# mLSTM mixer: order of the decode-sample norm and the last head's norm on the Vector, Pool and Tensor engines

A Trainium2 kernel in raw Bass, reviewed for correctness before it was run.

## The reference

~~~python
import math
import jax, jax.numpy as jnp
from jax import lax
import numpy as np
D_MODEL = 1024
BATCH = 1
SEQ = 512
DEPTH = 2
DEC_BATCH = 8
DEC_SEQ = 1
PAST_LEN = 4096
PAGE_SIZE = 128
N_MIXERS = 2
N_ML = (DEPTH + 1) // 2
N_GD = DEPTH // 2
N_MEM = 256
D_FF = 2816
FFN_RES = 0.5
EPS = 1e-6
ML_HEADS = 4
ML_DV = D_MODEL // ML_HEADS
ML_DQK = ML_DV // 2
ML_CHUNK = 64
ML_PROJ = 2 * ML_HEADS * ML_DQK + 2 * D_MODEL + 2 * ML_HEADS
GD_HEADS = 8
GD_DK = 128
GD_DV = D_MODEL // GD_HEADS
GD_CONV = 4
GD_CHUNK = 64
GD_QKV = 2 * GD_HEADS * GD_DK + GD_HEADS * GD_DV
GD_PROJ = GD_QKV + GD_HEADS * GD_DV + 2 * GD_HEADS
XA_HEADS = 4
XA_DH = D_MODEL // XA_HEADS
kernel_name = 'hybrid_mlstm_gdn_macaron_memory_step'
def rms_norm(x, g):
    xf = x.astype(jnp.float32)
    y = xf * lax.rsqrt(jnp.mean(xf * xf, axis=-1, keepdims=True) + EPS)
    return (y * g.astype(jnp.float32)).astype(x.dtype)
def head_rms(x, g):
    y = x * lax.rsqrt(jnp.mean(x * x, axis=-1, keepdims=True) + EPS)
    return y * g.astype(jnp.float32)
def l2_normalize(x):
    return x * lax.rsqrt(jnp.sum(x * x, axis=-1, keepdims=True) + EPS)
def swiglu(h, w_gate, w_up, w_down):
    return (jax.nn.silu(h @ w_gate) * (h @ w_up)) @ w_down
def pad_time(a, pad, value):
    if pad == 0:
        return a
    widths = [(0, 0)] * a.ndim
    widths[1] = (0, pad)
    return jnp.pad(a, widths, constant_values=value)
def chunk_layout(length, chunk):
    c = min(chunk, length)
    n_chunks = -(-length // c)
    return c, n_chunks, n_chunks * c - length
def to_chunks(a, n_chunks, c):
    b = a.shape[0]
    return jnp.moveaxis(a.reshape((b, n_chunks, c) + a.shape[2:]), 1, 0)
def from_chunks(a, length):
    n_chunks, b, c = a.shape[:3]
    return jnp.moveaxis(a, 0, 1).reshape((b, n_chunks * c) + a.shape[3:])[:, :length]
def mlstm_chunked(q, k, v, i_pre, log_f, C0, n0, m0):
    length = q.shape[1]
    c, n_chunks, pad = chunk_layout(length, ML_CHUNK)
    xs = (pad_time(q, pad, 0.0), pad_time(k, pad, 0.0), pad_time(v, pad, 0.0),
          pad_time(i_pre, pad, -jnp.inf), pad_time(log_f, pad, 0.0))
    xs = tuple(to_chunks(a, n_chunks, c) for a in xs)
    incl = jnp.tril(jnp.ones((c, c), dtype=bool))
    def step(carry, inp):
        C, nv, m = carry
        qc, kc, vc, ic, fc = [jnp.moveaxis(a, 2, 1) for a in inp]
        b = jnp.cumsum(fc, axis=-1)
        a_inter = b + m[..., None]
        dmat = jnp.where(incl, b[..., :, None] - b[..., None, :] + ic[..., None, :], -jnp.inf)
        m_t = jnp.maximum(a_inter, jnp.max(dmat, axis=-1))
        w_inter = jnp.exp(a_inter - m_t)
        s_qk = jnp.einsum('bhtd,bhsd->bhts', qc, kc) * jnp.exp(dmat - m_t[..., None])
        num = w_inter[..., None] * jnp.einsum('bhtd,bhde->bhte', qc, C) + jnp.einsum('bhts,bhse->bhte', s_qk, vc)
        den = w_inter * jnp.einsum('bhtd,bhd->bht', qc, nv) + jnp.sum(s_qk, axis=-1)
        h = num / jnp.maximum(jnp.abs(den), jnp.exp(-m_t))[..., None]
        m_new = m_t[..., -1]
        w_k = jnp.exp(b[..., -1:] - b + ic - m_new[..., None])
        carry_decay = jnp.exp(b[..., -1] + m - m_new)
        C_new = carry_decay[..., None, None] * C + jnp.einsum('bhs,bhsd,bhse->bhde', w_k, kc, vc)
        n_new = carry_decay[..., None] * nv + jnp.einsum('bhs,bhsd->bhd', w_k, kc)
        return (C_new, n_new, m_new), jnp.moveaxis(h, 1, 2)
    (C, nv, m), hs = lax.scan(step, (C0, n0, m0), xs)
    return from_chunks(hs, length), C, nv, m
def gdn_chunked(q, k, v, beta, log_g, S0):
    length = q.shape[1]
    c, n_chunks, pad = chunk_layout(length, GD_CHUNK)
    xs = tuple(to_chunks(pad_time(a, pad, 0.0), n_chunks, c) for a in (q, k, v, beta, log_g))
    incl = jnp.tril(jnp.ones((c, c), dtype=bool))
    strict = jnp.tril(jnp.ones((c, c), dtype=bool), -1)
    eye = jnp.eye(c, dtype=jnp.float32)
    def step(S, inp):
        qc, kc, vc, bc, gc = [jnp.moveaxis(a, 2, 1) for a in inp]
        gam = jnp.cumsum(gc, axis=-1)
        decay = jnp.exp(jnp.where(incl, gam[..., :, None] - gam[..., None, :], -jnp.inf))
        kk = jnp.einsum('bhtd,bhsd->bhts', kc, kc)
        a_mat = jnp.where(strict, bc[..., :, None] * kk * decay, 0.0) + eye
        u = lax.linalg.triangular_solve(a_mat, bc[..., None] * vc, left_side=True, lower=True, unit_diagonal=True)
        w = lax.linalg.triangular_solve(a_mat, (bc * jnp.exp(gam))[..., None] * kc,
                                        left_side=True, lower=True, unit_diagonal=True)
        u = u - jnp.einsum('bhtd,bhde->bhte', w, S)
        qk = jnp.einsum('bhtd,bhsd->bhts', qc, kc) * decay
        o = jnp.einsum('bhtd,bhde->bhte', qc * jnp.exp(gam)[..., None], S) + jnp.einsum('bhts,bhse->bhte', qk, u)
        g_last = gam[..., -1]
        k_dec = kc * jnp.exp(g_last[..., None] - gam)[..., None]
        S_new = jnp.exp(g_last)[..., None, None] * S + jnp.einsum('bhsd,bhse->bhde', k_dec, u)
        return S_new, jnp.moveaxis(o, 1, 2)
    S, os_ = lax.scan(step, S0, xs)
    return from_chunks(os_, length), S
def mlstm_mixer(h, w_in, b_i, b_f, g_head, w_out, C0, n0, m0):
    bsz, length, _ = h.shape
    f32 = jnp.float32
    hq = ML_HEADS * ML_DQK
    p = h @ w_in
    q, k, v, o, ig, fg = jnp.split(
        p, [hq, 2 * hq, 2 * hq + D_MODEL, 2 * hq + 2 * D_MODEL, 2 * hq + 2 * D_MODEL + ML_HEADS], axis=-1)
    q = q.astype(f32).reshape(bsz, length, ML_HEADS, ML_DQK)
    k = k.astype(f32).reshape(bsz, length, ML_HEADS, ML_DQK) * ML_DQK ** -0.5
    v = v.astype(f32).reshape(bsz, length, ML_HEADS, ML_DV)
    i_pre = ig.astype(f32) + b_i.astype(f32)
    log_f = jax.nn.log_sigmoid(fg.astype(f32) + b_f.astype(f32))
    hh, C, n, m = mlstm_chunked(q, k, v, i_pre, log_f, C0.astype(f32), n0.astype(f32), m0.astype(f32))
    hh = head_rms(hh, g_head.reshape(ML_HEADS, ML_DV)).reshape(bsz, length, D_MODEL)
    out = (hh * jax.nn.sigmoid(o.astype(f32))).astype(h.dtype)
    return out @ w_out, C, n, m
def gdn_mixer(h, conv_prev, w_in, conv_w, a_log, dt_bias, g_out, w_out, S0):
    bsz, length, _ = h.shape
    f32 = jnp.float32
    p = h @ w_in
    qkv, z, b_pre, a_pre = jnp.split(p, [GD_QKV, GD_QKV + D_MODEL, GD_QKV + D_MODEL + GD_HEADS], axis=-1)
    ext = jnp.concatenate([conv_prev.astype(qkv.dtype), qkv], axis=1)
    conv = ext[:, 0:length] * conv_w[0]
    for j in range(1, GD_CONV):
        conv = conv + ext[:, j:j + length] * conv_w[j]
    conv = jax.nn.silu(conv).astype(f32)
    new_conv = ext[:, length:]
    q, k, v = jnp.split(conv, [GD_HEADS * GD_DK, 2 * GD_HEADS * GD_DK], axis=-1)
    q = l2_normalize(q.reshape(bsz, length, GD_HEADS, GD_DK)) * GD_DK ** -0.5
    k = l2_normalize(k.reshape(bsz, length, GD_HEADS, GD_DK))
    v = v.reshape(bsz, length, GD_HEADS, GD_DV)
    beta = jax.nn.sigmoid(b_pre.astype(f32))
    log_g = -jnp.exp(a_log.astype(f32)) * jax.nn.softplus(a_pre.astype(f32) + dt_bias.astype(f32))
    o, S = gdn_chunked(q, k, v, beta, log_g, S0.astype(f32))
    o = head_rms(o, g_out) * jax.nn.silu(z.astype(f32).reshape(bsz, length, GD_HEADS, GD_DV))
    return o.reshape(bsz, length, D_MODEL).astype(h.dtype) @ w_out, S, new_conv
def mem_kv(mem, g_mem, w_k, w_v):
    bsz = mem.shape[0]
    m = rms_norm(mem, g_mem)
    k = (m @ w_k).reshape(bsz, N_MEM, XA_HEADS, XA_DH)
    v = (m @ w_v).reshape(bsz, N_MEM, XA_HEADS, XA_DH)
    return k, v
def cross_attend(h, k, v, w_q, w_o):
    bsz, length, _ = h.shape
    q = (h @ w_q).reshape(bsz, length, XA_HEADS, XA_DH)
    s = jnp.einsum('blhd,bmhd->bhlm', q, k.astype(q.dtype)).astype(jnp.float32) * XA_DH ** -0.5
    p = jax.nn.softmax(s, axis=-1).astype(h.dtype)
    o = jnp.einsum('bhlm,bmhd->blhd', p, v.astype(h.dtype)).reshape(bsz, length, D_MODEL)
    return o @ w_o
def _trunk(x, mem_k, mem_v, ml_C, ml_n, ml_m, gd_S, gd_conv, P):
    new_C, new_n, new_m, new_S, new_conv = [], [], [], [], []
    for layer in range(DEPTH):
        j = layer // N_MIXERS
        x = x + FFN_RES * swiglu(rms_norm(x, P['g_ffn1'][layer]), P['ffn1_w_gate'][layer],
                                 P['ffn1_w_up'][layer], P['ffn1_w_down'][layer])
        h = rms_norm(x, P['g_mix'][layer])
        if layer % N_MIXERS == 0:
            y, C, n, m = mlstm_mixer(h, P['ml_w_in'][j], P['ml_b_i'][j], P['ml_b_f'][j], P['ml_g_head'][j],
                                     P['ml_w_out'][j], ml_C[j], ml_n[j], ml_m[j])
            new_C.append(C)
            new_n.append(n)
            new_m.append(m)
        else:
            y, S, cv = gdn_mixer(h, gd_conv[j], P['gd_w_in'][j], P['gd_conv_w'][j], P['gd_a_log'][j],
                                 P['gd_dt_bias'][j], P['gd_g_out'][j], P['gd_w_out'][j], gd_S[j])
            new_S.append(S)
            new_conv.append(cv)
        x = x + y
        x = x + cross_attend(rms_norm(x, P['g_xattn'][layer]), mem_k[layer], mem_v[layer],
                             P['xa_w_q'][layer], P['xa_w_o'][layer])
        x = x + FFN_RES * swiglu(rms_norm(x, P['g_ffn2'][layer]), P['ffn2_w_gate'][layer],
                                 P['ffn2_w_up'][layer], P['ffn2_w_down'][layer])
    y = rms_norm(x, P['g_final'])
    return y, jnp.stack(new_C), jnp.stack(new_n), jnp.stack(new_m), jnp.stack(new_S), jnp.stack(new_conv)
def setup_inputs(seed: int = 0) -> dict:
    key = jax.random.key(seed)
    ks = iter(jax.random.split(key, 48))
    def nrm(shape, scale):
        return jax.random.normal(next(ks), shape, jnp.float32) * scale
    def unif(shape, lo, hi):
        return jax.random.uniform(next(ks), shape, jnp.float32, lo, hi)
    def gain(shape):
        return 1.0 + nrm(shape, 0.02)
    D = D_MODEL
    s_d = D ** -0.5
    s_ff = D_FF ** -0.5
    dt = jnp.exp(unif((N_GD, GD_HEADS), math.log(1e-3), math.log(1e-1)))
    return {
        'x_prompt': nrm((BATCH, SEQ, D), 1.0),
        'x_sample': nrm((DEC_BATCH, DEC_SEQ, D), 1.0),
        'mem_prompt': nrm((BATCH, N_MEM, D), 1.0),
        'cache_mem_k': nrm((DEPTH, DEC_BATCH, N_MEM, XA_HEADS, XA_DH), 1.0),
        'cache_mem_v': nrm((DEPTH, DEC_BATCH, N_MEM, XA_HEADS, XA_DH), 1.0),
        'state_mlstm_C': nrm((N_ML, DEC_BATCH, ML_HEADS, ML_DQK, ML_DV), 0.1),
        'state_mlstm_n': nrm((N_ML, DEC_BATCH, ML_HEADS, ML_DQK), 0.1),
        'state_mlstm_m': nrm((N_ML, DEC_BATCH, ML_HEADS), 1.0),
        'state_gdn_S': nrm((N_GD, DEC_BATCH, GD_HEADS, GD_DK, GD_DV), 0.1),
        'state_gdn_conv': nrm((N_GD, DEC_BATCH, GD_CONV - 1, GD_QKV), 1.0),
        'g_ffn1': gain((DEPTH, D)),
        'ffn1_w_gate': nrm((DEPTH, D, D_FF), s_d),
        'ffn1_w_up': nrm((DEPTH, D, D_FF), s_d),
        'ffn1_w_down': nrm((DEPTH, D_FF, D), s_ff),
        'g_mix': gain((DEPTH, D)),
        'ml_w_in': nrm((N_ML, D, ML_PROJ), s_d),
        'ml_b_i': -2.0 + nrm((N_ML, ML_HEADS), 0.1),
        'ml_b_f': unif((N_ML, ML_HEADS), 3.0, 6.0),
        'ml_g_head': gain((N_ML, ML_HEADS * ML_DV)),
        'ml_w_out': nrm((N_ML, D, D), s_d),
        'gd_w_in': nrm((N_GD, D, GD_PROJ), s_d),
        'gd_conv_w': nrm((N_GD, GD_CONV, GD_QKV), GD_CONV ** -0.5),
        'gd_a_log': jnp.log(unif((N_GD, GD_HEADS), 1.0, 16.0)),
        'gd_dt_bias': dt + jnp.log(-jnp.expm1(-dt)),
        'gd_g_out': gain((N_GD, GD_DV)),
        'gd_w_out': nrm((N_GD, D, D), s_d),
        'g_xattn': gain((DEPTH, D)),
        'g_mem': gain((DEPTH, D)),
        'xa_w_q': nrm((DEPTH, D, D), s_d),
        'xa_w_k': nrm((DEPTH, D, D), s_d),
        'xa_w_v': nrm((DEPTH, D, D), s_d),
        'xa_w_o': nrm((DEPTH, D, D), s_d),
        'g_ffn2': gain((DEPTH, D)),
        'ffn2_w_gate': nrm((DEPTH, D, D_FF), s_d),
        'ffn2_w_up': nrm((DEPTH, D, D_FF), s_d),
        'ffn2_w_down': nrm((DEPTH, D_FF, D), s_ff),
        'g_final': gain((D,)),
    }
def reference(x_prompt, x_sample, mem_prompt, cache_mem_k, cache_mem_v, state_mlstm_C, state_mlstm_n,
              state_mlstm_m, state_gdn_S, state_gdn_conv, g_ffn1, ffn1_w_gate, ffn1_w_up, ffn1_w_down, g_mix,
              ml_w_in, ml_b_i, ml_b_f, ml_g_head, ml_w_out, gd_w_in, gd_conv_w, gd_a_log, gd_dt_bias, gd_g_out,
              gd_w_out, g_xattn, g_mem, xa_w_q, xa_w_k, xa_w_v, xa_w_o, g_ffn2, ffn2_w_gate, ffn2_w_up,
              ffn2_w_down, g_final):
    P = {
        'g_ffn1': g_ffn1, 'ffn1_w_gate': ffn1_w_gate, 'ffn1_w_up': ffn1_w_up, 'ffn1_w_down': ffn1_w_down,
        'g_mix': g_mix,
        'ml_w_in': ml_w_in, 'ml_b_i': ml_b_i, 'ml_b_f': ml_b_f, 'ml_g_head': ml_g_head, 'ml_w_out': ml_w_out,
        'gd_w_in': gd_w_in, 'gd_conv_w': gd_conv_w, 'gd_a_log': gd_a_log, 'gd_dt_bias': gd_dt_bias,
        'gd_g_out': gd_g_out, 'gd_w_out': gd_w_out,
        'g_xattn': g_xattn, 'xa_w_q': xa_w_q, 'xa_w_o': xa_w_o,
        'g_ffn2': g_ffn2, 'ffn2_w_gate': ffn2_w_gate, 'ffn2_w_up': ffn2_w_up, 'ffn2_w_down': ffn2_w_down,
        'g_final': g_final,
    }
    f32 = jnp.float32
    mks, mvs = [], []
    for layer in range(DEPTH):
        k, v = mem_kv(mem_prompt, g_mem[layer], xa_w_k[layer], xa_w_v[layer])
        mks.append(k)
        mvs.append(v)
    prompt_mem_k = jnp.stack(mks)
    prompt_mem_v = jnp.stack(mvs)
    zC = jnp.zeros((N_ML, BATCH, ML_HEADS, ML_DQK, ML_DV), f32)
    zn = jnp.zeros((N_ML, BATCH, ML_HEADS, ML_DQK), f32)
    zm = jnp.zeros((N_ML, BATCH, ML_HEADS), f32)
    zS = jnp.zeros((N_GD, BATCH, GD_HEADS, GD_DK, GD_DV), f32)
    zconv = jnp.zeros((N_GD, BATCH, GD_CONV - 1, GD_QKV), x_prompt.dtype)
    y_prompt, p_C, p_n, p_m, p_S, p_conv = _trunk(x_prompt, prompt_mem_k, prompt_mem_v, zC, zn, zm, zS, zconv, P)
    y_sample, s_C, s_n, s_m, s_S, s_conv = _trunk(x_sample, cache_mem_k, cache_mem_v, state_mlstm_C, state_mlstm_n,
                                                  state_mlstm_m, state_gdn_S, state_gdn_conv, P)
    return (y_prompt, y_sample, prompt_mem_k, prompt_mem_v, p_C, p_n, p_m, p_S, p_conv, s_C, s_n, s_m, s_S, s_conv)
_drawn_inputs = setup_inputs
def setup_inputs(seed=0):
    import zlib
    import numpy as np
    out = dict(_drawn_inputs(seed))
    spreads = {}
    factors = {'ml_g_head': 3.755,
     'gd_g_out': 24.777,
     'g_xattn': 8.0,
     'g_mem': 2.82,
     'g_ffn2': 4.733,
     'g_final': 7.184}
    for name, (base, spread) in spreads.items():
        noise = np.random.default_rng([zlib.crc32(name.encode()), seed]).standard_normal(out[name].shape)
        drawn = base * np.exp(spread * noise) if base else spread * noise
        out[name] = __import__('jax').numpy.asarray(drawn.astype(out[name].dtype))
    for name, factor in factors.items():
        out[name] = (out[name] * factor).astype(out[name].dtype)
    return out
~~~

## The kernel before

This version failed with a data race:

~~~text
PsumBankConflict: PSUM bank conflict (core 0): PE WRITE(M) and the earlier DVE READ(M) both use PSUM bank 7, partitions 0-31, and nothing orders them: the earlier instruction is DVE instruction #488 and engine PE is only synchronized with DVE instructions through #484. Two engines may not access one 2048-byte PSUM bank within the same 32-partition quadrant at the same time, reads included and whether or not their bytes overlap (here partitions 0-127 on DVE and 0-127 on PE): the bank is one single-ported RAM per partition and the hardware does not arbitrate. On trn2 the NEFF runs to completion and NRT reports TRAINIUM_NC_ERROR_TYPE_PSUM_COLLISION (NRT_EXEC_COMPLETED_WITH_ERR, code 1004), a colliding read can return corrupted data and a colliding Activation or DVE write is mostly dropped; measured for every pairing of a PE write, an Activation read or write and a DVE read or write in one block, clean across quadrants and across banks. Order the two with a semaphore wait, or put them on different banks. (neuron-cc's scheduler fences such pairs, in a pass concourse does not run; Tile serializes the accesses to each PSUM bank.)
Prior Instruction I-20299 : DVE TensorCopy wait:S[ml_pe]>=44 out=[dt.float32@ml_t8_96_set+576:[[768, 128], [1, 64]]] in=[dt.float32@M_set+1600:[[2048, 128], [1, 64]]]  update:S[dve_own]++1
[cut]
~~~

Parts that the change does not touch are left out, as marked.

~~~python
from contextlib import ExitStack, contextmanager
import concourse.bass as bass
from concourse import mybir
ALU = mybir.AluOpType
ACT = mybir.ActivationFunctionType
AX = mybir.AxisListType
F32 = mybir.dt.float32
F32R = mybir.dt.float32r
BF16 = mybir.dt.bfloat16
P = 128
D = 1024
KC = D // P
LP = 512
NS = 8
T = LP + NS
TH = T // 2
FF = 2816
FC = FF // P
FH = FC // 2
NTG = 5
TG = T // NTG
NMEM = 256
MT = NMEM // P
XH = 4
XD = D // XH
MLH = 4
MLQ = 512
GH = 8
EPS = 1e-6
TB = LP // P
BIG = 1e30
# ... lines 32 to 60 left out
def program(nc, a, o):
    with ExitStack() as ctx:
        def sb(name, shape, dt=F32):
            return ctx.enter_context(nc.sbuf_tensor(name, shape, dt))
        def sem(name):
            return ctx.enter_context(nc.semaphore(name))
# ... lines 67 to 76 left out
        R = sb("R", [P, T])
# ... lines 78 to 101 left out
        ctx.enter_context(nc.sbuf_tensor("region", [P, room // 4], F32))
# ... lines 103 to 113 left out
        NP = FC
        AT_HID, AT_T = 12288, room - 2 * 4 * 4 * TH * 4
# ... lines 116 to 136 left out
        ACC = ctx.enter_context(nc.psum_tensor("ACC", [P, 4, 512], F32))
        M = ctx.enter_context(nc.psum_tensor("M", [P, 4, 512], F32))
# ... lines 139 to 174 left out
        VEC = ["g_ffn1:0", "g_ffn1:1", "g_mix:0", "g_mix:1", "g_xattn:0", "g_xattn:1", "g_mem:0", "g_mem:1",
# ... lines 176 to 230 left out
        ML_QK, ML_V, ML_O = [phase(name, "proj", 8, KC, by4(cols_src(a["ml_w_in"][0][:, at * P:(at + 8) * P])),
# ... lines 232 to 234 left out
        ML_OUT = out_proj("ml_out", a["ml_w_out"][0], "g_xattn:0", 0)
# ... lines 236 to 245 left out
        GD_K = phase("gd_k", "conv", 8, KC, by4(cols_src(a["gd_w_in"][0][:, 1024:2048])), norm=n_norm[0], n0=8)
        GD_Q = phase("gd_q", "conv", 8, KC, by4(cols_src(a["gd_w_in"][0][:, 0:1024])), n0=0)
        GD_V = phase("gd_v", "conv", 8, KC, by4(cols_src(a["gd_w_in"][0][:, 2048:3072])), n0=16)
        GD_CONV = [GD_K, GD_Q, GD_V]
        CONV = list(range(8, 16)) + list(range(8)) + list(range(16, 24))
        n_norm[0] += 1
        GD_Z = phase("gd_z", "projz", 8, KC, by4(cols_src(a["gd_w_in"][0][:, 3072:4096])), n0=24)
        GD_OUT = out_proj("gd_out", a["gd_w_out"][0], "g_xattn:1", 1)
        XA1 = attn_phases(1)
        FF21 = ffn(2, 1, "g_final")
        N_NORM = n_norm[0]
# ... lines 257 to 259 left out
        XG = 2 * KC * T * 4
# ... lines 261 to 290 left out
        scr_m = nc.dram_tensor("scr_m", (MLH, LP), F32).ap()
# ... lines 292 to 313 left out
        RING = 4
# ... lines 315 to 326 left out
        NT = [put(f"NT{c}", [P, GH, P]) for c in range(TB)]
# ... lines 328 to 341 left out
        W = nc.alloc_sbuf_tensor_at("W", [P, 32, 32], F32, offset=base_tmp)
# ... lines 343 to 345 left out
        scr_n = nc.dram_tensor("scr_n", (TB, GH, 4, 32, 32), F32).ap()
        scr_w = nc.dram_tensor("scr_w", (TB, GH, 4, 32, 32), F32).ap()
        scr_x = nc.dram_tensor("scr_x", (TB, GH, 4, 32, 32), F32).ap()
# ... lines 349 to 715 left out
        XA = [XA0, XA1]
# ... lines 717 to 720 left out
        VAL = [[0], [1, 2], [3], [4, 5, 6], [7]]
        at_pe = steps("at_pe", ["memT", "q8"] + [("qb", b) for b in range(6)] + [("kvN", 0), ("qb", 6), ("kvN", 1), ("qb", 7), "sT", "pT8"]
                      + [("s", 0), ("kvN", 2), ("kvN", 3)] + [("pv", b) for b in VAL[0]] + [("s", 1)]
                      + [x for h in range(XH) for x in [("t", h)] + [("pv", b) for b in VAL[h + 1]] + [("o", h)]
                         + ([("s", h + 2)] if h < XH - 2 else [])] + ["y8"])
        at_act = steps("at_act", ["msq", "memr", "memhi", "khi", ("kvN", 0), ("kvN", 1), "e8", ("kvN", 2), ("e", 0), ("kvN", 3),
                                  "vst"]
                       + [x for h in range(XH) for x in
                          [("pT", h)] + ([("e", h + 1), ("yh", h)] if h < XH - 1 else [])]
                       + ["y8", ("yh", XH - 1)])
        at_dve = steps("at_dve", ["ms", "memT", "memlo", "q", "q8"] + [("sc", b) for b in range(NS)]
                       + ["klo", "nb8", "pn8", "pT8", ("nb", 0), ("vlo", 0), ("pn", 0), ("vlo", 1), ("nb", 1)]
                       + [x for h in range(XH - 1) for x in [("pl", h), ("pn", h + 1), ("yl", h)]
                          + ([("nb", h + 2)] if h < XH - 2 else [])]
                       + [("pl", XH - 1), "o8", "yl8", ("yl", XH - 1)])
        at_pool = steps("at_pool", ["r"])
        def loads_of_setup():
# ... lines 738 to 749 left out
        SETUP = loads_of_setup()
        NVEC = 9
# ... lines 752 to 846 left out
        def pool_setup(pool, own):
# ... lines 848 to 858 left out
            for l in range(3):
                cur = masks[:, l, :]
                own.link(pool.memset(cur, 1.0))
                if l < 2:
                    B = 32 << l
# ... lines 864 to 871 left out
        class Quads:
            ORDER, FIRST, LAST = "1245637", "125637", "1456372"
            SLOT = {"1": 0, "5": 1, "6": 2, "7": 3, "2": 4, "3": 5}
            PAIRS = {"12": slice(0, 5, 4), "57": slice(1, 4, 2), "63": slice(2, 6, 3)}
            N_MM, N_SPLIT, N_POST = 7 * (NP - 2), 4 * (NP - 2) + 1, 3 * (NP - 2) + 1
# ... lines 877 to 926 left out
            def sp(self, sp, ph, m0=2, m1=NP):
                f = ph.ff
                for m in range(m0, m1):
# ... lines 930 to 934 left out
                    for t in (1, 0):
                        at = 2 * (1 - t)
                        sp.dma_start(wraw[:, m % 2, at:at + 2].rearrange("p i k c -> p (i k) c"),
                                     ph.tile(m, t)).then_inc(q_in[m % 2], 16)
# ... lines 939 to 1367 left out
        Q = Quads()
# ... lines 1369 to 1413 left out
        def dve_mem(dve, own, l):
            def mean():
                at_act.wait(dve, "msq", r=l)
                at_dve.done(dve.tensor_scalar(macc, macc, 1.0 / D, EPS, ALU.mult, ALU.add), "ms")
            def to_sbuf():
                at_pe.wait(dve, "memT", r=l)
# ... lines 1420 to 1427 left out
        def pool_mem(pool, l):
            at_dve.wait(pool, "ms", r=l)
            at_pool.done(pool.tensor_tensor(rm, macc, mhalf[:, 0:MT], ALU.pow), "r")
        def pe_mem(pe, l):
# ... lines 1432 to 1478 left out
        SCALE = float(XD) ** -0.5
# ... lines 1480 to 1510 left out
        def pe_attn(pe, l, phs):
# ... lines 1512 to 1541 left out
            for h in range(XH):
# ... lines 1543 to 1552 left out
                if h > 0:
                    at_dve.wait(pe, "yl", h - 1, r=l)
                for d in range(2):
                    c = slice((2 * h + d) * P, (2 * h + d + 1) * P)
# ... lines 1557 to 1564 left out
            for c in range(KC):
                mm = pe.transpose(M[:, 0, c * NS:(c + 1) * NS], o8n[:, c * P:(c + 1) * P], ident[0:NS, 0:NS])
            at_pe.done(mm, "y8")
            at_dve.wait(pe, "yl8", r=l)
        q40 = nc.alloc_sbuf_tensor_at("q40", [40, D], F32R, offset=base_sq)
# ... lines 1570 to 1579 left out
        def act_attn(act, own, l):
# ... lines 1581 to 1593 left out
            for h in range(XH):
# ... lines 1595 to 1602 left out
                if h < XH - 1:
                    high(h)
            at_pe.wait(act, "y8", r=l)
            at_act.done(act.activation(ay_hi[:, :, LP:T], M[:, 0, 0:KC * NS].rearrange("p (c b) -> p c b", b=NS), ACT.Copy), "y8")
            high(XH - 1)
        def dve_scores(dve, own, l):
# ... lines 1609 to 1644 left out
        def dve_attn(dve, own, l):
            def lo(h):
                at_act.wait(dve, "yh", h, r=l)
                at_dve.done(dve.tensor_tensor(ay_lo[:, 2 * h:2 * h + 2, 0:LP], M[:, 2:4, :],
                                              ay_hi[:, 2 * h:2 * h + 2, 0:LP].bitcast(F32), ALU.subtract), "yl", h)
            def bound(h):
                at_pe.wait(dve, "s", h, r=l)
                own.link(dve.tensor_reduce(st4, M[:, 0:2, :].rearrange("p a (b m) -> p (a b) m", b=2), AX.X, ALU.max))
                at_dve.done(dve.tensor_scalar(nb4, st4, -SCALE, None, ALU.mult), "nb", h)
            def normed(h):
                at_act.wait(dve, "e", h, r=l)
                own.link(dve.reciprocal(rd4, den4))
                at_dve.done(dve.tensor_tensor(pr[:], pr[:], rd4.unsqueeze(2).to_broadcast([P, TB, NMEM]), ALU.mult), "pn", h)
            bound(0)
            dve_v_low(dve, l, 0)
            normed(0)
            dve_v_low(dve, l, 1)
            bound(1)
            def low(h):
                at_act.wait(dve, "pT", h, r=l)
                at_dve.done(dve.tensor_tensor(prT_lo[:], ACC[:, 0:2, :], prT_hi[:].bitcast(F32), ALU.subtract), "pl", h)
            for h in range(XH - 1):
                low(h)
                normed(h + 1)
                lo(h)
                if h < XH - 2:
                    bound(h + 2)
            low(XH - 1)
            at_pe.wait(dve, "pv", NS - 1, r=l)
            at_dve.done(dve.tensor_copy(o8n.rearrange("p (a b) -> p a b", a=2), ACC[0:NS, 2:4, :]), "o8")
            at_act.wait(dve, "y8", r=l)
            at_dve.done(dve.tensor_tensor(ay_lo[:, :, LP:T], M[:, 0, 0:KC * NS].rearrange("p (c b) -> p c b", b=NS),
                                          ay_hi[:, :, LP:T].bitcast(F32), ALU.subtract), "yl8")
            lo(XH - 1)
        ML_UPD = [2, 0, 3, 1]
        ml_pe = steps("ml_pe", ["gates", "n0", "small"]
                      + [("vT", 0), ("kT", 0), ("kT", 1), ("vT", 1), ("vT", 2), ("kT", 2), ("kT", 3), ("vT", 3), ("hs", 1, 0),
                         ("vT", 4), ("hs", 1, 1), "n8", ("vT", 5), ("st", 0), "k8", ("vT", 6), ("st", 1), "mrow"]
                      + [("vT", 7), ("S", 0), ("hs", 2, 0), ("num", 0), ("st", 2), ("hs", 2, 1), ("nsq", 0), ("S", 1),
                         ("hs", 0, 0), ("num", 1), ("rb", 0), ("hs", 0, 1), ("nsq", 1), ("S", 2),
                         ("hs", 3, 0), ("num", 2), ("rb", 1), ("hs", 3, 1), ("nsq", 2), ("S", 3), ("num", 3), ("rb", 2), "nsq8"]
                      + [("nsq", 3), "v8", ("rb", 3)]
                      + [("out", h, q) for h in ML_UPD for q in range(2)])
        ml_act = steps("ml_act", ["lnf", "rse", "ex", "ksc", ("vN", 0), ("vN", 1), ("vN", 2), ("vN", 3), ("vN", 4), ("W", 0),
                                  ("vN", 5), ("vN", 6), ("stc", 0), "mrow", ("vN", 7)]
                       + [("sq", 0), ("stc", 1), ("W", 1), ("sig", 0), ("sq", 1), ("W", 2), ("sig", 1), ("yh", 0), ("sq", 2), ("W", 3),
                          ("sig", 2), ("yh", 1), ("sq", 3), ("sig", 3), ("yh", 2), "v8", ("yh", 3)]
                       + [("Ud", n) for n in range(MLH)])
        ml_dve = steps("ml_dve", ["graw", "rows", "sb", ("kw", 0), ("kw", 1), ("kw", 2), ("kw", 3), ("dg", 0), "n", "n8", "k8"]
                       + [("PT", 0), ("dg", 1), ("cp", 0), ("PT", 1), ("ms", 0), ("dg", 2), ("cp", 1), ("n", 0),
                          ("PT", 2), ("ms", 1), ("dg", 3), ("cp", 2), ("n", 1), ("PT", 3), ("ms", 2), "sq8", ("cp", 3), ("n", 2)]
                       + ["ms8", ("ms", 3), ("y", 2), "y8", ("n", 3), ("y", 3), ("yl", 2), ("yl", 3)]
                       + [("C", h, q) for h in ML_UPD for q in range(2)])
        ml_pool = steps("ml_pool", [("sa", 0), ("rt", 0), ("sa", 1), ("y", 0), ("rt", 1), ("yl", 0), ("sa", 2), ("y", 1), ("rt", 2),
                                    ("yl", 1), "r8", ("rt", 3)])
        ml_ld = sem("ml_ld")
        ml_mb_st = sem("ml_mb_st")
        ml_mb = [sem(f"ml_mb{h}") for h in range(MLH)]
        ml_cin = [sem(f"ml_cin{h}") for h in range(MLH)]
        ml_cout = [sem(f"ml_cout{h}") for h in range(MLH)]
        ml_rows = sem("ml_rows")
        ml_pc = sem("ml_pc")
        ml_out = sem("ml_out")
        class MLstm:
            uT = keep[:, 0:16]
            emT = keep[:, 16:32]
            wkT = keep[0:NS, 32:36]
            wS = keep[:, 36:52]
            SB = keep[:, 64:164].rearrange("p (h x) -> p h x", h=MLH)
            n0T = keep[:, 170:202].rearrange("p (b h) -> p h b", h=MLH)
            nk = keep[:, 220:236]
            rt = keep[:, 236:252]
            n0 = keep[0:32, 256:384]
            rs = keep[0:MLH, 384:408]
            rse = keep[0:MLH, 408:433]
            k8 = keep[0:NS, 440:952]
            m0T = small[0:MLH, 4:12]
            off = [0, 512, 896, 1152]
            Sbank = [(0, 0), (1, 0), (2, 0), (2, 256)]
            g4 = slice(0, MLH)
            gain = cols[:, vec_at["ml_g_head:0"]:vec_at["ml_g_head:0"] + KC]
            def C_of(self, h):
                return [ml_C0[:], tails[:, :, KC * P:KC * P + 256], ml_C2[:]][h]
            def C_one(self, h, b):
                return ml_vN[:, b // 2, (b % 2) * 256:(b % 2 + 1) * 256] if h == 3 else self.C_of(h)[:, b, :]
            def C_parts(self, ext, h):
# ... lines 1731 to 1759 left out
            def pe_hooks(self, pe):
# ... lines 1761 to 1832 left out
                def outputs(h):
                    if h == 0:
                        ml_act.wait(pe, "vN", 7)
                    else:
                        ml_dve.wait(pe, "ms", h - 1)
                    if h < MLH - 1:
                        self.state_query(pe, [2, 0, 3][h], 0)
# ... lines 1840 to 1856 left out
                def sample_sums():
                    ml_dve.wait(pe, "sq8")
                    ml_pe.done(pe.matmul(M[:, 3, 64:128], ones[:], ml_t8[:, 8, :], start=True, stop=True), "nsq8")
                q = {0: lambda: (value_rows(7), scores(0)), 1: lambda: (outputs(0), state(2, 4, 2))}
                for h in range(1, MLH):
# ... lines 1862 to 1883 left out
            def spread(self, pe, h):
                ml_pool.wait(pe, "rt", h)
                for b in range(TB):
                    r = self.by_head(self.rt, h)[:, b:b + 1]
                    mm = pe.matmul(M[:, 2, b * P:(b + 1) * P], r.to_broadcast([P, P]), ident[:], start=True, stop=True)
                ml_pe.done(mm, "rb", h)
            def pe(self, pe):
# ... lines 1891 to 1895 left out
                self.spread(pe, MLH - 1)
                ml_pool.wait(pe, "yl", 1)
                ml_dve.wait(pe, "y8")
            def pe_updates(self, pe):
                def outer(n):
# ... lines 1901 to 1913 left out
                u.update({n: lambda n=n: outer(n) for n in (5, 6, 7)})
                return u, {5: lambda: outer(4)}, {(0, 2 * h): lambda h=h: ml_dve.wait(pe, "yl", h) for h in (2, 3)}
            def act_hooks(self, act, own):
                g = self.g4
# ... lines 1918 to 2005 left out
            def act(self, act, own):
# ... lines 2007 to 2010 left out
                self.high(act, MLH - 1)
                ml_dve.wait(act, "yl", MLH - 1)
                self.diagonal(act, 0)
                act.wait_ge(ml_out, 16 * 2)
# ... lines 2015 to 2027 left out
            def dve_hooks(self, dve, own):
# ... lines 2029 to 2084 left out
                    ml_dve.done(dve.tensor_copy(ml_t8[:, 4, 0:32].rearrange("p (b h) -> p h b", h=MLH), t8(2)), "n")
                def sample_norm_two():
                    ml_pe.wait(dve, "n8")
                    h4 = lambda ap: ap.rearrange("p (h b) -> p h b", h=MLH)
                    own.link(dve.tensor_tensor(t8(0), em, em, ALU.mult))
                    own.link(dve.tensor_copy(ml_t8[:, 7, 16:32], M[:, 3, 0:16]))
                    own.link(dve.tensor_copy(t8(1), h4(M[:, 3, 64:96])))
                    own.link(dve.tensor_tensor(t8(1), t8(1), t8(1), ALU.mult))
                    own.link(dve.tensor_tensor(t8(5), t8(1), t8(0), ALU.max))
                    own.link(dve.tensor_scalar(t8(5), t8(5), EPS, None, ALU.mult))
                    own.link(dve.tensor_tensor(t8(1), h4(M[:, 3, 96:128]), wk, ALU.mult))
                    ml_dve.done(dve.tensor_copy(ml_n0[:], M[0:32, 3, 128:256]), "n8")
                def sample_keys():
                    ml_pe.wait(dve, "k8")
                    ml_dve.done(dve.tensor_tensor(self.k8.rearrange("p (h d) -> p h d", h=MLH),
                                                  M[0:NS, 3, :].rearrange("p (h d) -> p h d", h=MLH),
                                                  self.wkT.unsqueeze(2).to_broadcast([NS, MLH, P]), ALU.mult), "k8")
                def probs(h):
                    ml_act.wait(dve, "W", h)
                    ml_pe.wait(dve, "S", h)
                    dve.tensor_tensor(ml_PT[:, 0:512], ml_PT[:, 0:512], M[:, 0, :], ALU.mult)
                    dve.tensor_tensor(ml_PT[:, 512:896], ml_PT[:, 512:896], M[:, 1, 0:384], ALU.mult)
                    ml_dve.done(dve.tensor_tensor(ml_PT[:, 896:1280], ml_PT[:, 896:1280], M[:, 2, 0:384], ALU.mult), "PT", h)
                def copied(h):
                    ml_act.wait(dve, "sq", h)
                    ml_dve.done(dve.tensor_copy(pm[:, 8 + 2 * h:10 + 2 * h, 0:LP], M[:, 0:2, :]), "cp", h)
                qk = {0: lambda: dve_gates(dve, gm_hi, gm_lo, 0), 2: raw_rows, 4: rows_one, 5: rows_two, 7: columns}
                v = {1: lambda: (keys(0), keys(1)), 3: lambda: (keys(2), keys(3), masked(0)), 4: sample_norm, 5: sample_norm_two,
                     6: sample_keys}
                first = {2 * h: lambda h=h: probs(h) for h in range(MLH)}
                first.update({2 * h + 1: lambda h=h: copied(h) for h in range(MLH)})
                first[7] = lambda: (copied(MLH - 1), self.normed(dve, MLH - 2), self.sample_means(dve, own), self.means(dve, own, MLH - 1))
                q = {0: lambda: masked(1), 2: lambda: (self.means(dve, own, 0), masked(2)), 3: lambda: self.normed(dve, 0),
                     4: lambda: (self.means(dve, own, 1), masked(3)), 5: lambda: self.normed(dve, 1),
                     6: lambda: (self.means(dve, own, 2), self.sample_outputs(dve, own))}
                return qk, v, q, first
            def means(self, dve, own, h):
                ml_pe.wait(dve, "nsq", h)
                n, e = self.by_head(self.nk, h), self.by_head(self.emT, h)
                if h < MLH - 1:
                    c = [2, 0, 3][h]
                    own.link(dve.tensor_copy(ml_t8[:, 7, 16 * c:16 * c + 16], M[:, 3, 16 * h + 16:16 * h + 32]))
                own.link(dve.tensor_copy(n, M[:, 3, 0:4]))
                own.link(dve.tensor_tensor(n, n, n, ALU.mult))
                own.link(dve.tensor_tensor(n, n, e, ALU.max))
                own.link(dve.tensor_scalar(n, n, EPS, None, ALU.mult))
                ml_dve.done(dve.scalar_tensor_tensor(n, M[:, 3, 4:8], 1.0 / 256, n, ALU.mult, ALU.add), "ms", h)
            def normed(self, dve, h):
                ml_pe.wait(dve, "rb", h)
                for c in (2 * h, 2 * h + 1):
                    n = pm[:, 8 + c, 0:LP]
                    ins = dve.scalar_tensor_tensor(n, n, gcol("ml_g_head:0", c), M[:, 2, :], ALU.mult, ALU.mult)
                ml_dve.done(ins, "n", h)
            def sample_outputs(self, dve, own):
                t8 = lambda n: ml_t8[:, n, 0:32].rearrange("p (h b) -> p h b", h=MLH)
                heb = lambda n: ml_t8[:, n, :].rearrange("p (h e b) -> p h e b", h=MLH, e=2)
                v8 = pm[:, 8:16, LP:T].rearrange("p (h e) b -> p h e b", e=2)
                own.link(dve.tensor_tensor(heb(6), v8, t8(1).unsqueeze(2).to_broadcast([P, MLH, 2, NS]), ALU.mult))
                own.link(dve.tensor_tensor(heb(7), heb(7), self.SB[:, :, 0:8].unsqueeze(2).to_broadcast([P, MLH, 2, NS]), ALU.mult))
                own.link(dve.tensor_tensor(ml_t8[:, 7, :], ml_t8[:, 7, :], ml_t8[:, 6, :], ALU.add))
                ml_dve.done(dve.tensor_tensor(ml_t8[:, 8, :], ml_t8[:, 7, :], ml_t8[:, 7, :], ALU.mult), "sq8")
            def dve(self, dve, own):
                t8 = lambda n: ml_t8[:, n, 0:32].rearrange("p (h b) -> p h b", h=MLH)
                heb = lambda n: ml_t8[:, n, :].rearrange("p (h e b) -> p h e b", h=MLH, e=2)
                cb = lambda n: ml_t8[:, n, :].rearrange("p (c b) -> p c b", b=NS)
                last = MLH - 1
                def gated(h):
                    ml_act.wait(dve, "sig", h)
                    ml_dve.wait(dve, "n", h)
                    z = pm[:, 16 + 2 * h:18 + 2 * h, 0:LP]
                    ml_dve.done(dve.tensor_tensor(z, z, pm[:, 8 + 2 * h:10 + 2 * h, 0:LP], ALU.mult), "y", h)
                def low(h):
                    ml_act.wait(dve, "yh", h)
                    c = slice(2 * h, 2 * h + 2)
                    ml_dve.done(dve.tensor_tensor(ml_y_lo[:, c, 0:LP], pm[:, 16 + 2 * h:18 + 2 * h, 0:LP],
                                                  ml_y_hi[:, c, 0:LP].bitcast(F32), ALU.subtract), "yl", h)
                gated(last - 1)
                ml_pool.wait(dve, "r8")
                own.link(dve.tensor_tensor(heb(0), heb(7), t8(11).unsqueeze(2).to_broadcast([P, MLH, 2, NS]), ALU.mult))
                own.link(dve.tensor_tensor(cb(0), cb(0), self.gain.unsqueeze(2).to_broadcast([P, KC, NS]), ALU.mult))
                ml_act.wait(dve, "sig", last)
                own.link(dve.tensor_tensor(cb(0), cb(0), pm[:, 16:24, LP:T], ALU.mult))
                ml_pe.wait(dve, "v8")
                own.link(dve.tensor_copy(ml_y_hi[:, :, LP:T], cb(0)))
                ml_dve.done(dve.tensor_tensor(ml_y_lo[:, :, LP:T], cb(0), ml_y_hi[:, :, LP:T].bitcast(F32), ALU.subtract), "y8")
                self.normed(dve, last)
                gated(last)
                low(last - 1)
                low(last)
                split_next(dve_split, dve, ML_O, 3)
            def sample_means(self, dve, own):
                t8 = lambda n: ml_t8[:, n, 0:32].rearrange("p (h b) -> p h b", h=MLH)
                heb = lambda n: ml_t8[:, n, :].rearrange("p (h e b) -> p h e b", h=MLH, e=2)
                ml_pe.wait(dve, "nsq8")
                own.link(dve.tensor_copy(ml_t8[:, 9, :], M[:, 3, 64:128]))
                own.link(dve.tensor_tensor(t8(10), heb(9)[:, :, 0, :], heb(9)[:, :, 1, :], ALU.add))
                ml_dve.done(dve.scalar_tensor_tensor(t8(10), t8(10), 1.0 / 256, t8(5), ALU.mult, ALU.add), "ms8")
            def dve_updates(self, dve):
                def update(n):
                    h, q = ML_UPD[n // 2], n % 2
                    ml_pe.wait(dve, "out", h, q)
                    for b in range(4 * q, 4 * q + 4):
                        c = self.C_one(h, b)
                        ins = dve.scalar_tensor_tensor(c, c, self.SB[:, h, b:b + 1],
                                                       M[:, 2 * q + (b % 4) // 2, (b % 2) * 256:(b % 2 + 1) * 256], ALU.mult, ALU.add)
                    ml_dve.done(ins, "C", h, q)
                u = {n + 1: lambda n=n: update(n) for n in range(4)}
                u[5] = lambda: (update(4), update(5))
                u[6] = lambda: update(6)
                u[7] = lambda: update(7)
                return u
            def pool(self, pool, own):
                def added(h):
                    ml_act.wait(pool, "sq", h)
                    ml_pool.done(pool.tensor_tensor(self.sq()[:, 0:TB], self.sq()[:, 0:TB], self.sq()[:, TB:2 * TB], ALU.add), "sa", h)
                def roots(h):
                    ml_dve.wait(pool, "ms", h)
                    ml_pool.done(pool.tensor_tensor(self.by_head(self.rt, h), self.by_head(self.nk, h), mhalf[:, 0:4], ALU.pow), "rt", h)
                def gated(h):
                    ml_act.wait(pool, "sig", h)
                    ml_dve.wait(pool, "n", h)
                    z = pm[:, 16 + 2 * h:18 + 2 * h, 0:LP]
                    ml_pool.done(pool.tensor_tensor(z, z, pm[:, 8 + 2 * h:10 + 2 * h, 0:LP], ALU.mult), "y", h)
                def low(h):
                    ml_act.wait(pool, "yh", h)
                    c = slice(2 * h, 2 * h + 2)
                    ml_pool.done(pool.tensor_tensor(ml_y_lo[:, c, 0:LP], pm[:, 16 + 2 * h:18 + 2 * h, 0:LP],
                                                    ml_y_hi[:, c, 0:LP].bitcast(F32), ALU.subtract), "yl", h)
                added(0)
                roots(0)
                added(1)
                gated(0)
                roots(1)
                low(0)
                added(2)
                gated(1)
                roots(2)
                low(1)
                ml_dve.wait(pool, "ms8")
                ml_pool.done(pool.tensor_tensor(ml_t8[:, 11, 0:32], ml_t8[:, 10, 0:32], mhalf[:, 0:32], ALU.pow), "r8")
                roots(3)
        def pe_gates(pe, n):
            pe.wait_ge(g_split, n + 1)
            hi, lo = (gm_hi, gm_lo) if n == 0 else (gg_hi, gg_lo)
            for k in range(KC):
                for h in range(2):
                    out, m = M[:, 2 + h - n, 0:TH], slice(h * TH, h * TH + TH)
                    pe.matmul(out, hi[:, k, :], xg_hi[:, k, m], start=k == 0, stop=False)
                    pe.matmul(out, hi[:, k, :], xg_lo[:, k, m], start=False, stop=False)
                    mm = pe.matmul(out, lo[:, k, :], xg_hi[:, k, m], start=False, stop=k == KC - 1)
            return mm
        def act_gates(act, hi, n):
            act.wait_ge(g_in, 32 * (n + 1))
            act.activation(hi[:], gm_raw[:], ACT.Copy).then_inc(g_hi, 1)
        def dve_gates(dve, hi, lo, n):
            dve.wait_ge(g_hi, n + 1)
            dve.tensor_tensor(lo[:], gm_raw[:], hi[:].bitcast(F32), ALU.subtract).then_inc(g_split, 1)
        MLX = MLstm()
        G2 = range(2)
        UPDATES = list(range(GH))
        EARLY = {(0, 1): 0, (1, 1): 1, (2, 0): 2, (2, 1): 3}
        gd_pe = steps("gd_pe", ["cs", ("sq", 0), ("sq", 1), "gates"] + [("sq", q) for q in range(2, 8)] + ["small"]
                      + [("sq", q) for q in range(8, 12)] + [("gb", 0, 0), ("gb", 0, 1), ("kk", 0, 0), ("sq", 12), ("sq", 13),
                                                             ("kk", 0, 1), ("sq", 14), ("sq", 15), ("qk", 0, 0), ("qk", 0, 1)]
                      + [(s, c, g) for c in range(1, TB) for s in ("gb", "kk", "qk") for g in G2] + ["n8", "qk8", "k8"]
                      + [(s, 0, g) for s in ("v", "kt") for g in G2] + [("cv", n) for n in range(3)]
                      + [(s, 0, g) for s in ("y5", "x5", "xt5", "y6", "xt6") for g in G2]
                      + [x for c in range(TB - 1) for x in
                         [("v", c + 1, g) for g in G2] + ([("sk", EARLY[c, 0])] if (c, 0) in EARLY else [])
                         + [(s, c if s in ("u", "o", "ds") else c + 1, g) for s in ("u", "kt", "y5", "o", "ds", "x5", "xt5")
                            for g in G2] + [("fs", c)] + [(s, c + 1, g) for s in ("y6", "ks") for g in G2]
                         + [("fb", c, g) for g in G2] + ([("sk", EARLY[c, 1])] if (c, 1) in EARLY else [])
# ... lines 2257 to 2272 left out
        gd_dve = steps("gd_dve", ["cst", "graw", "rows", "kn", "small", "gt", ("dg", 0, 0), ("dg", 0, 1), "ntg", ("nt", 0), "qn", ("qk", 0)]
# ... lines 2274 to 2276 left out
                       + [x for c in range(TB - 1) for x in
                          [(s, c if s == "s" else c + 1, g) for s in ("kd", "s", "X5", "XT5") for g in G2] + [("ms", c), ("fr", c)]
                          + [("r", c + 1, g) for g in G2] + [("n", c, g) for g in G2]
                          + ([("skc", EARLY[c, 1])] if (c, 1) in EARLY else [])
                          + [("XT6", c + 1, g) for g in G2] + ([("skc", EARLY[c + 1, 0])] if (c + 1, 0) in EARLY else [])]
                       + [("u8", 0), ("ms", TB - 1), ("fr", TB - 1), ("u8", 1)]
                       + [("n", TB - 1, g) for g in G2] + ["ms8", ("y", TB - 1), "y8", ("s", TB - 1, 0), ("s", TB - 1, 1)]
                       + [("S8", h) for h in UPDATES])
        gd_pool = steps("gd_pool", [("qe", c) for c in range(TB)] + ["zt", "w0", "zx", ("r5", 0), ("r6", 0), ("r5", 1), ("r6", 1)]
# ... lines 2286 to 2298 left out
        class Gdn:
# ... lines 2300 to 2304 left out
            SB = keep[:, 400:560].rearrange("p (h x) -> p h x", h=GH)
# ... lines 2306 to 2312 left out
            U = keep[:, 824:888].rearrange("p (h b) -> p h b", b=NS)
# ... lines 2314 to 2316 left out
            HIGH = [2, 0, 3, 1]
# ... lines 2318 to 2346 left out
            def sp(self, sp):
# ... lines 2348 to 2382 left out
                gd_pool.wait(sp, "y", TB - 2)
                gd_dve.wait(sp, "y8")
                for h in range(4, GH):
                    sp.dma_start(self.state_of(h), self.state_in(h)).then_inc(gd_sR, 16)
# ... lines 2387 to 2475 left out
            def pe(self, pe):
                A = lambda g: ACC[:, 2 * g, :]
                B = lambda g: ACC[:, 2 * g + 1, :]
                C = lambda g: M[:, 2 * g, :]
                E = lambda g: M[:, 2 * g + 1, :]
# ... lines 2481 to 2616 left out
            def second_half(self, pe):
                gd_dve.wait(pe, "y", TB - 1)
                gd_dve.wait(pe, "y8")
            def outer(self, pe, h):
                n = UPDATES.index(h)
# ... lines 2622 to 2682 left out
            def act(self, act, own):
# ... lines 2684 to 2720 left out
                def root(c):
                    gd_dve.wait(act, "ms", c)
                    r = self.rs[:, c * GH:(c + 1) * GH]
                    gd_act.done(act.activation(r, r, ACT.Sqrt), "sr", c)
# ... lines 2725 to 2762 left out
                high(TB - 1)
                gd_dve.wait(act, "ms8")
                gd_act.done(act.activation(self.gs8, self.gs8, ACT.Sqrt), "fr8")
                updates(1)
                gd_act.wait(act, "u8", 1)
                gd_dve.wait(act, "y8")
                self.spread(act, 0)
            def spread(self, act, n):
# ... lines 2771 to 2919 left out
            def dve(self, dve, own):
# ... lines 2921 to 2923 left out
                C = lambda g: self.four(M[:, 2 * g, :])
                E = lambda g: self.four(M[:, 2 * g + 1, :])
# ... lines 2926 to 2941 left out
                def state(c):
                    for g in G2:
                        gd_pe.wait(dve, "ds", c, g)
                        gd_pe.wait(dve, "o", c, g)
                        A = (ACC if c < TB - 1 else M)[:, 2 * g, :]
# ... lines 2947 to 2955 left out
                def rest(c):
                    for g in G2:
# ... lines 2958 to 2963 left out
                        gd_dve.done(ins, "r", c, g)
                def means(c):
                    gd_pe.wait(dve, "fs", c)
                    at = slice(c * GH, (c + 1) * GH)
                    gd_dve.done(dve.scalar_tensor_tensor(self.rs[:, at], ACC[:, 1, 0:GH], 1.0 / P, self.qn[:, at],
                                                         ALU.mult, ALU.add), "ms", c)
                def roots(c):
                    gd_act.wait(dve, "sr", c)
                    r = self.rs[:, c * GH:(c + 1) * GH]
                    gd_dve.done(dve.reciprocal(r, r), "fr", c)
                def normed(c):
                    gd_pool.wait(dve, "oz", c)
                    for g in G2:
# ... lines 2977 to 3004 left out
                for c in range(TB - 1):
# ... lines 3006 to 3010 left out
                    fifth(n)
                    means(c)
                    roots(c)
                    gd_act.wait(dve, "v", n)
                    rest(n)
                    normed(c)
                    if (c, 1) in EARLY:
                        seen(EARLY[c, 1], 0)
# ... lines 3019 to 3022 left out
                sample(0)
                means(c)
                roots(c)
                sample(1)
                normed(c)
                gd_pe.wait(dve, "fs8")
                gd_dve.done(dve.tensor_scalar(self.gs8, ACC[:, 2, 64:128], 1.0 / P, EPS, ALU.mult, ALU.add), "ms8")
                gd_act.wait(dve, "yh", c)
                gd_dve.done(dve.tensor_tensor(gy_lo[:, :, ts(c)], gp[:, 24:32, ts(c)], gy_hi[:, :, ts(c)].bitcast(F32),
# ... lines 3032 to 3037 left out
                own.link(dve.tensor_copy(gy_hi[:, :, LP:T], y))
                gd_dve.done(dve.tensor_tensor(gy_lo[:, :, LP:T], y, gy_hi[:, :, LP:T].bitcast(F32), ALU.subtract), "y8")
                state(c)
            def pool(self, pool, own):
# ... lines 3042 to 3092 left out
        GDX = Gdn()
# ... lines 3094 to 3099 left out
        NRES = n_res[0] - 1
# ... lines 3101 to 3171 left out
        def pe_attention(pe, l, phs):
# ... lines 3173 to 3177 left out
            pe_attn(pe, l, phs)
            pe_phase(pe, phs[3], mid={0: lambda: at_dve.wait(pe, "yl", XH - 1, r=l)})
        def act_attention(act, own, l, phs, ready):
            act_phase(act, phs[0], after=act_mem(act, own, l, ready))
# ... lines 3182 to 3361 left out
_INS = ['x_prompt', 'x_sample', 'mem_prompt', 'cache_mem_k', 'cache_mem_v', 'state_mlstm_C', 'state_mlstm_n',
# ... lines 3363 to 3366 left out
_OUTS = [("y_prompt", (LP, D), (1, LP, D)), ("y_sample", (NS, D), (NS, 1, D)),
# ... lines 3368 to 3373 left out
def kernel(**inputs):
# ... lines 3375 to 3380 left out
    for name in _INS:
        v = _np.ascontiguousarray(inputs[name])
        arrays[f"in_{name}"] = v
        a[name] = nc.dram_tensor(f"in_{name}", v.shape, _mybir.dt.from_np(v.dtype), kind="ExternalInput").ap()
    for name, shape, _ in _OUTS:
        o[name] = nc.dram_tensor(f"out_{name}", shape, F32, kind="ExternalOutput").ap()
# ... lines 3387 to 3390 left out
~~~

## The change

The mLSTM mixer normalises each prompt head with `means(h)` and the eight decode samples with `sample_means`, and both take their sums from PSUM bank `M[:, 3, :]`. The change runs `means` for the last head first and `sample_means` after it. The wait on `("nsq", 3)` then covers both matmuls, and the separate wait on `"nsq8"` goes away. The Pool engine follows the same order, computing `("rt", 3)` before `"r8"`, and the two step lists are rewritten to match.

~~~diff
--- before.py
+++ after.py
@@ -1692,12 +1692,12 @@
                        + [("Ud", n) for n in range(MLH)])
         ml_dve = steps("ml_dve", ["graw", "rows", "sb", ("kw", 0), ("kw", 1), ("kw", 2), ("kw", 3), ("dg", 0), "n", "n8", "k8"]
                        + [("PT", 0), ("dg", 1), ("cp", 0), ("PT", 1), ("ms", 0), ("dg", 2), ("cp", 1), ("n", 0),
                           ("PT", 2), ("ms", 1), ("dg", 3), ("cp", 2), ("n", 1), ("PT", 3), ("ms", 2), "sq8", ("cp", 3), ("n", 2)]
-                       + ["ms8", ("ms", 3), ("y", 2), "y8", ("n", 3), ("y", 3), ("yl", 2), ("yl", 3)]
+                       + [("ms", 3), "ms8", ("y", 2), "y8", ("n", 3), ("y", 3), ("yl", 2), ("yl", 3)]
                        + [("C", h, q) for h in ML_UPD for q in range(2)])
         ml_pool = steps("ml_pool", [("sa", 0), ("rt", 0), ("sa", 1), ("y", 0), ("rt", 1), ("yl", 0), ("sa", 2), ("y", 1), ("rt", 2),
-                                    ("yl", 1), "r8", ("rt", 3)])
+                                    ("yl", 1), ("rt", 3), "r8"])
         ml_ld = sem("ml_ld")
         ml_mb_st = sem("ml_mb_st")
         ml_mb = [sem(f"ml_mb{h}") for h in range(MLH)]
         ml_cin = [sem(f"ml_cin{h}") for h in range(MLH)]
@@ -2112,9 +2112,9 @@
                 v = {1: lambda: (keys(0), keys(1)), 3: lambda: (keys(2), keys(3), masked(0)), 4: sample_norm, 5: sample_norm_two,
                      6: sample_keys}
                 first = {2 * h: lambda h=h: probs(h) for h in range(MLH)}
                 first.update({2 * h + 1: lambda h=h: copied(h) for h in range(MLH)})
-                first[7] = lambda: (copied(MLH - 1), self.normed(dve, MLH - 2), self.sample_means(dve, own), self.means(dve, own, MLH - 1))
+                first[7] = lambda: (copied(MLH - 1), self.normed(dve, MLH - 2), self.means(dve, own, MLH - 1), self.sample_means(dve, own))
                 q = {0: lambda: masked(1), 2: lambda: (self.means(dve, own, 0), masked(2)), 3: lambda: self.normed(dve, 0),
                      4: lambda: (self.means(dve, own, 1), masked(3)), 5: lambda: self.normed(dve, 1),
                      6: lambda: (self.means(dve, own, 2), self.sample_outputs(dve, own))}
                 return qk, v, q, first
@@ -2174,9 +2174,8 @@
                 split_next(dve_split, dve, ML_O, 3)
             def sample_means(self, dve, own):
                 t8 = lambda n: ml_t8[:, n, 0:32].rearrange("p (h b) -> p h b", h=MLH)
                 heb = lambda n: ml_t8[:, n, :].rearrange("p (h e b) -> p h e b", h=MLH, e=2)
-                ml_pe.wait(dve, "nsq8")
                 own.link(dve.tensor_copy(ml_t8[:, 9, :], M[:, 3, 64:128]))
                 own.link(dve.tensor_tensor(t8(10), heb(9)[:, :, 0, :], heb(9)[:, :, 1, :], ALU.add))
                 ml_dve.done(dve.scalar_tensor_tensor(t8(10), t8(10), 1.0 / 256, t8(5), ALU.mult, ALU.add), "ms8")
             def dve_updates(self, dve):
@@ -2219,11 +2218,11 @@
                 added(2)
                 gated(1)
                 roots(2)
                 low(1)
+                roots(3)
                 ml_dve.wait(pool, "ms8")
                 ml_pool.done(pool.tensor_tensor(ml_t8[:, 11, 0:32], ml_t8[:, 10, 0:32], mhalf[:, 0:32], ALU.pow), "r8")
-                roots(3)
         def pe_gates(pe, n):
             pe.wait_ge(g_split, n + 1)
             hi, lo = (gm_hi, gm_lo) if n == 0 else (gg_hi, gg_lo)
             for k in range(KC):
~~~

## The check

The check is the build for the chip, then a run in the instruction-level simulator with its race detector on. The run must end, and the outputs must be finite and agree with the reference within bounds. The ways it can end:

A. it passes
B. a data race: two accesses to the same memory (SBUF, PSUM or DRAM) that nothing orders, a PSUM bank conflict among them
C. a semaphore race: a wait that different increments can meet, or an increment or clear that is not ordered with a wait and can change what the wait sees
D. deadlock or hang: instructions wait on each other for ever, whether the build finds the cycle, the simulator stops, or the run times out
E. NaN or inf turns up in an output or on the way
F. wrong values: finite, but they differ from the reference by more than the check allows
G. a read of memory that was never written or still holds another tile's data, or an access out of bounds
H. the build refuses the kernel: no space, an operand or instruction that the hardware rules do not allow, or a check of the builder such as low-precision accumulation
I. the chip stops the program with an error

## The review, before the run

**The reported conflict.** Bank 7 is `M[:, 3, :]`. Counting `ml_pe`, `"nsq8"` is step 44 and `("nsq", 3)` is step 45. The reported read waited for 44 and starts at `M` offset 1600 = 3*512+64, so it is the copy of `M[:, 3, 64:128]` into `ml_t8[:, 9, :]`.

PE was synchronised with DVE through #484. Counting back from #488 gives two instructions of `normed(2)`, one of `copied(3)`, then `"sq8"` at #484. `sample_sums` waits for exactly that step. The colliding write is therefore most likely `("nsq", 3)`, the next PE work in that bank.

**After the change.** `means(3)` begins with `ml_pe.wait(dve, "nsq", h)`, value 45. Every DVE read of bank 7 in `first[7]` now follows both PE writes. Dropping the wait for 44 is sound because 45 on the same counter implies it, and DVE runs in order.

**Does the sample sum survive until it is read?** `nsq8` writes columns 64:128. `means` reads its sums from 0:8, and the state queries that it copies occupy 16:64. A starting matmul in the bank clears written-bits, not data, as the Trainium skill's PSUM page says. The kernel already relies on this when `means(h)` reads columns 0:4, 4:8 and 16h+16:16h+32 together.

**Next PE write to bank 7.** The `out` matmuls with q=1 use banks 2 and 3 of `M`. They follow `ml_dve.wait(pe, "y8")`, and `"y8"` comes after both `("ms", 3)` and `"ms8"`. `spread(3)` writes only `M[:, 2, :]`. It waits for `("rt", 3)`, hence for `("ms", 3)`, which follows the `normed(2)` read of that bank.

**Least trusted place.** The body of `"v8"` in `pe` is not shown. It runs between `("nsq", 3)` and `("rb", 3)`. If it wrote bank 7 behind a wait on `("ms", 3)`, the moved sample read would be exposed. Eight rows of 1024 values need two banks. Bank 6 is unlikely, since `spread(3)` overwrites it with no visible wait on ACT. `M[:, 0:2]`, freed by `("cp", 3)`, is the natural place, but no shown line closes this.

**Step lists against emission.**
- DVE emits cp 3, n 2, ms 3, ms8, then y 2, y8, n 3, y 3, yl 2, yl 3. The new `ml_dve` list agrees.
- Pool emits yl 1, rt 3, r8. The new `ml_pool` list agrees.
- Waits go by name, so their values move with the lists.

**Deadlock.**
- `("nsq", 3)` needs nothing from DVE past #484; the old run showed PE reaching it.
- Pool then gets ms 3 and ms8 without needing anything in return.
- DVE waits for r8 only after y 2, and y 2 does not need r8.
- PE gets rt 3 earlier than before and produces rb 3 for `normed(3)`.
- ACT's yh 2 needs y 2, and yh 3 needs y 3. No cycle is visible.

**SBUF slots of `ml_t8`.**
- Slot 7 is complete before `sample_outputs`: head 1 comes from `sample_norm_two`, heads 2, 0 and 3 from `means(0..2)`.
- Slot 8 is read by PE after `"sq8"`.
- Slots 9 and 10 are chained with `own.link`; slot 5 was written much earlier.
- Pool reads slot 10 after `"ms8"`, and DVE reads slot 11 after `"r8"`. `means(3)` touches none of these slots.

**Numerics.** The order swap changes no arithmetic. The factor is (sum/256 + EPS·max(den², em²))^-0.5 applied to the numerator, which equals the reference's head norm of the quotient.

**Remaining risk.** The earlier run stopped inside the mLSTM mixer. The state updates, attention, GDN and the FFNs after it are unconfirmed by that run, though the change leaves them alone. A second bank conflict or a value fault there is possible.

A 0.74, B 0.13, C 0.01, D 0.03, E 0.01, F 0.05, G 0.01, H 0.01, I 0.01

Forecast: A.

## The result

The version passed the check. It also gave the right result on a Trainium2 chip.

## Why

The earlier run fixes the fault. The DVE copy into `ml_t8[:, 9, :]` reads `M` at offset 1600, which is 3*512+64, so it is `M[:, 3, 64:128]` in bank 7. It had waited for `ml_pe` >= 44. In the `ml_pe` list, `"nsq8"` is step 44 and `("nsq", 3)` is step 45, so PE still had that step to run while DVE read. The report's line for the PE write is cut, and the body that issues `("nsq", 3)` is left out. `means` reads that step's sums from `M[:, 3, 4:8]`, so its write lands in the same bank and is most likely the colliding one. The bank is one RAM per partition, so disjoint columns give no protection.

PE was ordered only through DVE instruction #484. Back from #488, two instructions of `normed(2)` and one of `copied(3)` leave `"sq8"` at #484, provided nothing else is issued between. `sample_sums` waits for exactly that step.

**Order of the bank-7 accesses now.** `first[7]` calls `self.means(dve, own, MLH - 1)` before `self.sample_means(dve, own)`. `means` opens with `ml_pe.wait(dve, "nsq", h)`, which is 45 for head 3. DVE runs in order, so the sample copy also comes after step 45 and needs no wait of its own. No PE wait was added; the sample read simply moved behind both writes, where the reads of `means` already were.

**Next writer of bank 7.** In the shown code PE continues with `spread(3)`, which writes `M[:, 2, :]`, and then `ml_dve.wait(pe, "y8")`. In `ml_dve`, `"y8"` follows both `("ms", 3)` and `"ms8"`. `"v8"`, step 46, lies between and its body is left out. The run with the race detector on found no conflict there.

**The sample sums outlive the later group.** `nsq8` writes columns 64:128 with `start=True`. The state-query columns that `means` copies are 16:32, 32:48 and 48:64, and its own sums are in 0:8. A starting matmul clears the bank's written-bits in those quadrants but leaves the data, as the Trainium skill's PSUM page says. The PE order of the two groups did not change. The correct outputs agree with this.

**Step lists.** `ml_dve` now has `("ms", 3), "ms8"` and `ml_pool` has `("rt", 3), "r8"`, matching the order in which the code issues them. `roots(3)` waits for `("ms", 3)`, then `r8` waits for `"ms8"`. DVE waits for `r8` only after issuing both, so no cycle arises.

**Other forms of the edit (not run).**
- Dropping `ml_pe.wait(dve, "nsq8")` but keeping the old call order. By the `ml_pe` waits shown, DVE would then have seen PE only through `("rb", 2)`, step 43, and could read columns 64:128 before `nsq8` wrote them.
- Swapping the calls but not the `ml_dve` list. The names of the two steps would no longer match what completes. How `steps` reacts is not shown.
- The Pool swap looks unnecessary for correctness. With `r8` still ahead of `roots(3)`, Pool would only reach `("rt", 3)` later.

**What is not settled.** The edit was run only as a whole, so its parts are not separated. The body of `"v8"` and the start of the first `"out"` groups are in omitted lines; apart from the waits on `"y8"` and `("yl", 2)`, `("yl", 3)` that are shown, the evidence that they keep off banks in use is the clean run.

## On a chip

A simulator pass leaves open whether the chip's own timing and activation-table accuracy give the same outcome; the PSUM page says a bank collision is not arbitrated, and the ScalarE page says the tables are approximate. The order repaired here rests on semaphore waits in the code and not on timing, and this version also gave the right result on a Trainium2 chip.

## The review in hindsight

The forecast was right. The deciding step was "Dropping the wait for 44 is sound because 45 on the same counter implies it, and DVE runs in order", together with the count that put `"nsq8"` at 44 and `("nsq", 3)` at 45. It also followed bank 7 to its next shown writer and found `"y8"` behind both reads.

It named `"v8"` as the place that no shown line closes and kept 0.13 for B. The run showed no conflict there.

One real gap is small. The review followed bank 7 to the `out` matmuls but not bank 6. `normed(3)` reads `M[:, 2, :]` after `"y8"`, and the q=1 groups write `M[:, 2]`, so the wait on `"y8"` alone does not protect that read. The change did not touch this order and the run found it clean, so other waits must cover it. A shown candidate is `ml_dve.wait(pe, "yl", h)` for h in (2, 3) in `pe_updates`, since `("yl", 2)` follows `("n", 3)` in `ml_dve`; whether it precedes the first q=1 group is in omitted lines. The identification of #484 also assumed that no other DVE instruction falls between; the number fits, but this was not shown.

## What to carry to other kernels

When two results of one engine share a PSUM bank, a reader that waits only for the first can collide with the write of the second, even in other columns. Moving the read behind the wait for the last write can remove that collision without a new wait. Check then that the earlier data survive the later group, that each later access to the bank by another engine is ordered after both reads, and that the move closes no cycle of waits. When such a reorder also drops a wait, check that an equal or higher count of the same counter is waited for earlier on the same in-order engine, and that every step list still matches the order of issue.
